# A change to a kernel

A Trainium2 kernel in Tile for eight cores. Each change is traced through the code before it is run; then its result is given, and at the end why.

## The inputs

From the reference program:

~~~python
D_MODEL = 2048
BATCH = 1
SEQ = 512
DEPTH = 1
POOL_WINDOWS = (2, 4, 8, 16)
N_POOL_GROUPS = len(POOL_WINDOWS)
POOL_GROUP_WIDTH = D_MODEL // 8
POOL_WIDTH = N_POOL_GROUPS * POOL_GROUP_WIDTH
HEAD_DIM = 128
N_HEADS = D_MODEL // (2 * HEAD_DIM)
ATTN_WIDTH = N_HEADS * HEAD_DIM
Q_BLOCK = 128
N_BRANCHES = 2
BRANCH_WIDTH = POOL_WIDTH
IN_WIDTH = POOL_WIDTH + 3 * ATTN_WIDTH + N_HEADS
N_EXPERTS = 16
N_EXPERT_GROUPS = 4
EXPERTS_PER_GROUP = N_EXPERTS // N_EXPERT_GROUPS
TOP_K = 2
D_EXPERT = D_MODEL // 2
DISPATCH_BLOCK = 128
N_MOD = 6
EPS = 1e-6
kernel_name = "hybrid_pool_fox_grouped_moe_adaln"
_drawn_inputs = setup_float32
def setup_float32(seed: int = 0) -> dict:
    key = jax.random.key(0)
    ks = jax.random.split(key, 20)
    nrm = jax.random.normal
    D = D_MODEL
    return {
        "x": nrm(ks[0], (BATCH, SEQ, D), jnp.float32),
        "c": nrm(ks[1], (BATCH, D), jnp.float32),
        "w_ada": nrm(ks[2], (DEPTH, D, N_MOD * D), jnp.float32) * (0.5 * D ** -0.5),
        "b_ada": 0.01 * nrm(ks[3], (DEPTH, N_MOD * D), jnp.float32),
        "norm_mix": 1.0 + 0.1 * nrm(ks[4], (DEPTH, D), jnp.float32),
        "norm_moe": 1.0 + 0.1 * nrm(ks[5], (DEPTH, D), jnp.float32),
        "w_in": nrm(ks[6], (DEPTH, D, IN_WIDTH), jnp.float32) * D ** -0.5,
        "b_forget": 3.0 + 0.5 * nrm(ks[7], (DEPTH, N_HEADS), jnp.float32),
        "w_pool": nrm(ks[8], (DEPTH, N_POOL_GROUPS, POOL_GROUP_WIDTH, POOL_GROUP_WIDTH), jnp.float32) * POOL_GROUP_WIDTH ** -0.5,
        "pool_scale": 1.0 + 0.1 * nrm(ks[9], (DEPTH, POOL_WIDTH), jnp.float32),
        "w_branch": nrm(ks[10], (DEPTH, N_BRANCHES, BRANCH_WIDTH, D), jnp.float32) * BRANCH_WIDTH ** -0.5,
        "w_gate": nrm(ks[11], (DEPTH, D, N_BRANCHES * D), jnp.float32) * D ** -0.5,
        "b_gate": 0.01 * nrm(ks[12], (DEPTH, N_BRANCHES * D), jnp.float32),
        "w_out": nrm(ks[13], (DEPTH, D, D), jnp.float32) * D ** -0.5,
        "w_router": nrm(ks[14], (D, N_EXPERTS), jnp.float32) * D ** -0.5,
        "b_router": 0.01 * nrm(ks[15], (N_EXPERTS,), jnp.float32),
        "w_exp_gate": nrm(ks[16], (DEPTH, N_EXPERTS, D, D_EXPERT), jnp.float32) * D ** -0.5,
        "w_exp_up": nrm(ks[17], (DEPTH, N_EXPERTS, D, D_EXPERT), jnp.float32) * D ** -0.5,
        "w_exp_down": nrm(ks[18], (DEPTH, N_EXPERTS, D_EXPERT, D), jnp.float32) * D_EXPERT ** -0.5,
        "norm_final": 1.0 + 0.1 * nrm(ks[19], (D,), jnp.float32),
    }
def setup_float32(seed=0):
    import zlib
    import numpy as np
    out = dict(_drawn_inputs(seed))
    spreads = {}
    factors = {'b_ada': 2.71, 'b_gate': 46.703, 'pool_scale': 2.769}
    for name, (base, spread) in spreads.items():
        noise = np.random.default_rng([zlib.crc32(name.encode()), seed]).standard_normal(out[name].shape)
        drawn = base * np.exp(spread * noise) if base else spread * noise
        out[name] = __import__('jax').numpy.asarray(drawn.astype(out[name].dtype))
    for name, factor in factors.items():
        out[name] = (out[name] * factor).astype(out[name].dtype)
    return out
def setup_inputs():
    return {k: jnp.asarray(v).astype(jnp.bfloat16) for k, v in setup_float32(0).items()}
~~~

## The kernel

This version passes the check below. Parts that the changes do not touch are left out, as marked.

~~~python
import numpy as np
import ml_dtypes
import concourse.bass as bass
from concourse import mybir
BF = mybir.dt.bfloat16
F32 = mybir.dt.float32
I32 = mybir.dt.int32
AF = mybir.ActivationFunctionType
OP = mybir.AluOpType
AX = mybir.AxisListType
GROUPS = [list(range(8))]
# ... lines 12 to 17 stand in the diff
        "c": (None, A8),
        "w_ada": (None, A8, None),
        "b_forget": (None, A8),
        "w_branch": (None, None, None, A8),
        "w_out": (None, A8, None),
        "w_exp_gate": (None, A8, None, None),
        "w_exp_up": (None, A8, None, None),
        "w_exp_down": (None, A8, None, None),
    }
# ... lines 27 to 48 stand in the diff
    pair = (tok(p)[:, None] == tok(p)[None, :]).astype(float)
    cf = np.concatenate([eye, tri, ones, pair], 1).astype(np.float32)
    pc = np.zeros((8, 560), np.float32)
    for r in range(8):
        w = 2 ** (r // 2 + 1)
        pc[r, :512] = 1.0 / np.minimum(np.arange(512) + 1, w)
# ... lines 55 to 58 left out
    return cb, cf, pc
def kernel(tc, ins, outs):
# ... lines 61 to 63 left out
    cb_d = nc.inline_tensor(cbn, name="cb_tab")
    cf_d = nc.inline_tensor(cfn, name="cf_tab")
    pc_d = nc.inline_tensor(pcn, name="pc_tab")
    pid = nc.sync.partition_id()
    V, S, G, PE = nc.vector, nc.scalar, nc.gpsimd, nc.tensor
    with tc.sbuf_pool(name="sb", bufs=1) as sb, tc.psum_pool(name="pmm", bufs=4) as pmm, \
            tc.psum_pool(name="ptr", bufs=2) as ptr, tc.psum_pool(name="psm", bufs=2) as psm:
        def T(name, shape, dt, off):
            return sb.tile(shape, dt, name=name, offset=int(off))
        def mm(shape=(128, 512), dt=F32):
            return pmm.tile(list(shape), dt, name="mm", tag="mm")
        def trp(shape, dt):
            return ptr.tile(list(shape), dt, name="tr", tag="tr")
        def sm(shape, dt=F32):
            return psm.tile(list(shape), dt, name="sm", tag="sm")
        slot = lambda s: 8 * K * s
        TMP = 0
        WB = 128 * K
# ... lines 82 to 103 stand in the diff
        def evac(dst, src, scale=None):
            evac_n[0] += 1
            if evac_n[0] % 2:
                if scale is None:
                    V.tensor_copy(dst, src)
                else:
                    V.tensor_scalar(dst, src, float(scale), None, OP.mult)
            else:
                if scale is None:
                    S.activation(dst, src, AF.Copy)
                else:
                    S.activation(dst, src, AF.Copy, scale=float(scale))
        def exchange(dst, src, **kw):
            with tc.collective(replica_groups=GROUPS, shared_outs=[dst], sems=1) as cc:
                (r,) = cc.sems
                inc = cc.remote_dma_broadcast_einops(dst, src, remote_sem=r, **kw)
                cc.wait_inc(r, inc, acquire=[dst])
        cc2 = C("cc2", [128, 2], BF)
        nc.sync.dma_start(out=cc2[:], in_=ins["c"][0].rearrange("(k p) -> p k", p=128))
        wA = T("wA", [128, 2, 4096], BF, slot(2))
# ... lines 124 to 137 stand in the diff
        nc.sync.dma_start(out=vecs[112:128, :], in_=ins["norm_moe"][0].rearrange("(j p) -> j p", p=128))
# ... lines 139 to 155 stand in the diff
        wu = T("wu", [128, 16, 128], BF, 64 * K + 4352 + 8192)
        win = ins["w_in"][0].rearrange("(k p) n -> p k n", p=128)
        load(wv[:, :, 128:136], win[:, :, 4096:4104])
        for hf in range(2):
            ks = slice(8 * hf, 8 * hf + 8)
# ... lines 161 to 194 stand in the diff
        cs = C("cs", [128, 2], F32)
        ct = C("ct", [128, 2], F32)
        chl = C("chl", [128, 2, 2], BF)
        S.activation(ct[:], cc2[:], AF.Tanh, scale=0.5)
        V.scalar_tensor_tensor(ct[:], ct[:], 1.0, cc2[:], OP.add, OP.mult)
        V.tensor_scalar(cs[:], ct[:], 0.5, None, OP.mult)
        V.tensor_copy(chl[:, :, 0], cs[:])
        V.tensor_tensor(chl[:, :, 1], cs[:], chl[:, :, 0], OP.subtract)
        def gemv(w, ncol, name, goff):
            ps = sm([128, ncol, 2])
            for b in range(ncol):
# ... lines 206 to 222 stand in the diff
        vT2 = C("vT2", [128, 32], F32)
        V.tensor_copy(vT2[:], vps2[:, 0:32])
        V.tensor_tensor(modA[:], modA[:], vT[:, 0:32], OP.add)
        a1 = C("a1", [128, 16], F32)
        V.scalar_tensor_tensor(a1[:], modA[:, 16:32], 1.0, vT[:, 96:112], OP.add, OP.mult)
        hT = T("hT", [128, 16, 512], BF, 81 * K)
        nhalf = C("nhalf", [128, 1], F32)
        G.memset(nhalf[:], -0.5)
# ... lines 231 to 238 stand in the diff
        for k in range(16):
            ps = trp([128, 512], BF)
            for t in range(4):
                PE.transpose(ps[:, t * 128:(t + 1) * 128], xt[t][:, k * 128:(k + 1) * 128], ident)
            if k % 2:
                V.tensor_scalar(hT[:, k, :], ps[:], a1[:, k:k + 1], modA[:, k:k + 1], OP.mult, OP.add)
            else:
                S.activation(hT[:, k, :], ps[:], AF.Identity, bias=modA[:, k:k + 1], scale=a1[:, k:k + 1])
        vps_ = [sm([128, 2, 136]) for _ in range(2)]
        for k in range(16):
            for t in range(4):
# ... lines 250 to 256 stand in the diff
        V.tensor_tensor(fl[:], fl[:], pc[:, 4:12].unsqueeze(1).to_broadcast([128, 4, 8]), OP.mult)
        z = C("z", [128, 4], F32)
        V.tensor_reduce(z[:], fl[:], axis=AX.X, op=OP.add)
        bff = C("bff", [128, 1], F32)
        V.tensor_copy(bff[:], bfg[:])
        V.tensor_scalar(z[:], z[:], bff[:], None, OP.add)
        az = C("az", [128, 4], F32)
        V.scalar_tensor_tensor(az[:], z[:], -1.0, z[:], OP.mult, OP.max)
        S.activation(az[:], az[:], AF.Exp, scale=-1.0)
        S.activation(az[:], az[:], AF.Ln, bias=1.0)
# ... lines 267 to 271 left out
        for t in range(3):
            V.tensor_tensor(lx[:, t + 1:t + 2], lx[:, t:t + 1], lf[:, t:t + 1], OP.add)
        fps = trp([128, 4], F32)
        PE.matmul(fps[:], lhsT=trif, rhs=lf[:], start=True, stop=False)
        PE.matmul(fps[:], lhsT=onesf, rhs=lx[:], start=False, stop=True)
        fb4 = T("fb4", [128, 4, 128], F32, TMP + 1 * K)
        fcol = C("fcol", [128, 4], F32)
        V.tensor_copy(fcol[:], fps[:])
        for t in range(4):
            V.tensor_scalar(fb4[:, t, :], onesf, fcol[:, t:t + 1], None, OP.mult)
# ... lines 282 to 288 left out
        for w_, dst, sc in ((wq, qT, 128.0 ** -0.5), (wk, kT, 1.0)):
# ... lines 290 to 297 left out
        Pb = [T(f"Pb{i}", [128, 128 * (i + 1)], BF, TMP + 13 * K + 256 * acc[i]) for i in range(4)]
        PT = [T(f"PT{i}", [128, 128 * (i + 1)], BF, TMP + 15 * K + 512 + 256 * acc[i]) for i in range(4)]
# ... lines 300 to 302 left out
        for i in range(4):
            n = (i + 1) * 128
            ps = mm()
            PE.matmul(ps[:, :n], lhsT=qT[:, i * 128:(i + 1) * 128], rhs=kT[:, :n], start=True, stop=False, skip_group_check=True)
            PE.matmul(ps[:, i * 128:n], lhsT=ident, rhs=mask, start=False, stop=True, skip_group_check=True)
            V.tensor_tensor(Sb[i][:, :n], ps[:, :n], Fb[:, :n], OP.subtract)
            V.tensor_reduce(mx[:, i:i + 1], Sb[i][:, :n], axis=AX.X, op=OP.max, negate=True)
            S.activation(Pb[i][:, :n], Sb[i][:, :n], AF.Exp, bias=mx[:, i:i + 1], accum_out=rs[:, i:i + 1])
            V.reciprocal(rs[:, i:i + 1], rs[:, i:i + 1])
            V.tensor_scalar(Pb[i][:, :n], Pb[i][:, :n], rs[:, i:i + 1], None, OP.mult)
            pt = trp([128, 512], BF)
            for j in range(i + 1):
                PE.transpose(pt[:, j * 128:(j + 1) * 128], Pb[i][:, j * 128:(j + 1) * 128], ident)
            V.tensor_copy(PT[i][:, :n], pt[:, :n])
        aps = mm()
        for i in range(4):
            for j in range(i + 1):
                PE.matmul(aps[:, i * 128:(i + 1) * 128], lhsT=vt[:, j, :], rhs=PT[i][:, j * 128:(j + 1) * 128],
                          start=(i == 0 and j == 0), stop=j == i, skip_group_check=True)
# ... lines 322 to 328 stand in the diff
        u0 = T("u0", [128, 528], F32, TMP + 21 * K)
        u1 = T("u1", [128, 528], F32, TMP + 21 * K + 2112)
        G.memset(u0[:, 0:16], 0.0)
        G.memset(u1[:, 0:16], 0.0)
        S.activation(u0[:, 16:528], ups[:], AF.Copy)
        V.tensor_tensor(u1[:, 16:528], u0[:, 16:528], u0[:, 15:527], OP.add)
        cur, nxt = u1, T("u2", [128, 528], F32, TMP + 21 * K + 4224)
        G.memset(nxt[:, 0:16], 0.0)
        for j in range(3):
            sh = 2 << j
            V.scalar_tensor_tensor(nxt[:, 16:528], cur[:, 16 - sh:528 - sh], pc[:, j:j + 1], cur[:, 16:528], OP.mult, OP.add)
            cur, nxt = nxt, cur
        V.tensor_tensor(cur[:, 16:528], cur[:, 16:528], invc[:], OP.mult)
        poT = T("poT", [128, 512], BF, TMP + 18 * K)
# ... lines 343 to 351 stand in the diff
            for dk in range(2):
# ... lines 353 to 359 stand in the diff
            for ci in range(2):
                for dk in range(2):
                    PE.matmul(ps[:, ci, :], lhsT=wpT[:, g, dk, ci * 128:(ci + 1) * 128], rhs=wb[0][:, 2 * g + dk, :],
                              start=(ci == 0 and dk == 0), stop=dk == 1, skip_group_check=True)
            evac(wp[:, 2 * g:2 * g + 2, :], ps[:])
        hb = C("hb", [128, 4], F32)
        V.tensor_scalar(hb[:], vT2[:, 16:20], 0.5, None, OP.mult)
        tg = [T(f"tg{i}", [128, 512], F32, 113 * K + 2 * K * i if i < 3 else TMP + 28 * K) for i in range(4)]
        for n in range(2):
            for m in range(2):
                ps = mm()
# ... lines 371 to 379 stand in the diff
        V.tensor_copy(mrow[:, 48:64], modB[:, 48:64])
# ... lines 381 to 464 stand in the diff
                PE.transpose(ps[:, b, :], h2[:, (4 * c + b) * 128:(4 * c + b + 1) * 128], identf)
            psv = ps[:].rearrange("p b (t h i) -> p h b t i", t=4, h=2)
            for h in range(2):
                dst = h2T[:, 4 * c:4 * c + 4, h, :].rearrange("p b (t i) -> p b t i", t=4)
                if h:
                    S.activation(dst, psv[:, h], AF.Copy)
                else:
                    V.tensor_copy(dst, psv[:, h])
        lg = sm([64, 16])
        n = 0
        for b in range(8):
            for h in range(2):
                PE.matmul(lg[:], lhsT=h2T[:, b, h, :],
# ... lines 478 to 483 left out
        S.activation(pr[:], lg[:], AF.Exp, bias=nm[:], accum_out=se[:])
        V.reciprocal(se[:], se[:])
        V.tensor_scalar(pr[:], pr[:], se[:], None, OP.mult)
        sel = C("sel", [64, 4, 4], F32)
        V.tensor_tensor(sel[:].rearrange("p a b -> p (a b)"), pr[:], brf[:], OP.add)
# ... lines 489 to 510 left out
        V.tensor_scalar(gmk[:], iota[0:64, 0:4], gif[:, 0:1], None, OP.is_equal)
        big = C("big", [64, 4], F32)
        V.tensor_scalar(big[:], gmk[:], 1.0, 1e30, OP.subtract, OP.mult)
        ms = C("ms", [64, 4, 4], F32)
        V.tensor_tensor(ms[:], sel[:], gmk[:].unsqueeze(2).to_broadcast([64, 4, 4]), OP.mult)
        V.tensor_tensor(ms[:], ms[:], big[:].unsqueeze(2).to_broadcast([64, 4, 4]), OP.add)
# ... lines 517 to 522 left out
        V.tensor_scalar(mk[:], iota[0:64, 0:16], gif[:, 0:1], None, OP.is_equal)
        V.tensor_scalar(mk2[:], iota[0:64, 0:16], gif[:, 1:2], None, OP.is_equal)
        V.tensor_tensor(mk[:], mk[:], mk2[:], OP.add)
        V.tensor_tensor(mk2[:], mk[:], pr[:], OP.mult)
        V.tensor_reduce(se[:], mk2[:], axis=AX.X, op=OP.add)
# ... lines 528 to 537 stand in the diff
        m8 = C("m8", [128, 2, 4], F32)
# ... lines 539 to 557 stand in the diff
            for e in range(2):
                V.tensor_scalar(Sel[:, t, e, :], iota, pos[:, e, t:t + 1], None, OP.is_equal)
# ... lines 560 to 570 stand in the diff
        for e in range(2):
            for j in range(4):
                seq += [("g", e, j), ("u", e, j)]
            for j in range(4):
                seq.append(("d", e, j))
# ... lines 576 to 602 stand in the diff
                for mq in range(4):
                    m = hf * 4 + mq
# ... lines 605 to 643 stand in the diff
~~~

## The check

Each version is built for the chip and then run in the instruction-level simulator with its race detector on. The run must end, and the outputs must be finite and agree with the reference within bounds. A version can fail by a data race, a semaphore race, a deadlock, NaN or inf, wrong values, a read of memory that it has not written, or a refusal by the build. The simulator fills memory that was never written with NaN and refuses most reads of bytes that still belong to an earlier tile. Tile gives a tile its slot at its first write; tiles of one tag take their slots in the order in which the code first writes them, while other ready work may be reordered; a deadlock over slots is found when the kernel is built.

## Change 1, to the kernel above

~~~diff
--- before.py
+++ after.py
@@ -12,6 +12,7 @@
 A8 = ("core_a", "core_b", "hbm")
 K = 1024
 CAP = 128
+OVERFLOW = False
 EPS = 1e-6
 def input_shard_spec():
     return {
@@ -27,22 +28,20 @@
 def _consts():
     p = np.arange(128)
     eye = np.eye(128)
-    E = np.zeros((128, 8, 128))
-    for t in range(4):
-        for h in range(2):
-            E[p, t * 2 + h, t * 32 + h * 16 + p % 16] = 1
+    E = np.zeros((128, 240))
+    E[p, 112 + p % 16] = 1
     mask = np.where(p[None, :] > p[:, None], -1e30, 0.0)
     ones = np.ones((128, 128))
     tri_strict = (p[:, None] < p[None, :]).astype(float)
     iota = np.broadcast_to(p[None, :], (128, 128)).astype(float)
-    hsel = np.zeros((128, 5, 128))
+    hsel = np.zeros((128, 6, 128))
     hp = (p // 16) % 2
-    for m in range(5):
+    for m, (v, half) in enumerate(((0, hp), (1, hp), (2, hp), (3, 0 * hp), (3, 0 * hp + 1), (4, hp))):
         for k in range(80):
-            hsel[k, m, :] = (k // 8 == 2 * m + hp)
+            hsel[k, m, :] = (k // 8 == 2 * v + half)
     maskj = (p[:, None] % 8 == np.arange(8)[None, :]).astype(float)
     cb = np.concatenate(
-        [eye, mask, ones, tri_strict, iota, E.reshape(128, -1), hsel.reshape(128, -1), maskj], 1
+        [eye, mask, ones, tri_strict, iota, E, hsel.reshape(128, -1), maskj], 1
     ).astype(ml_dtypes.bfloat16)
     tri = (p[:, None] <= p[None, :]).astype(float)
     tok = lambda a: (a // 32) * 16 + a % 16
@@ -82,22 +81,25 @@
         LA = 148 * K
         PB = 164 * K
         BC = 180 * K
-        X1 = 194 * K
-        co = [198 * K]
+        X1 = 198 * K
+        co = [202 * K]
         def C(name, shape, dt):
             n = int(np.prod(shape[1:])) * (4 if dt in (F32, I32) else 2)
             o = co[0]
             co[0] += (n + 31) // 32 * 32
             return T(name, shape, dt, o)
         prev = []
-        DEPTH = 3
-        def load(dst, src):
+        DEPTH = 2
+        def sync_dep(i, on, why):
+            tc.add_manual_dep(
+                i.ins, on.ins.name,
+                mybir.DependencyInfo(mybir.DependencyClass.Sync, mybir.DependencyReason.DATA), reason=why)
+        def load(dst, src, after=None):
             i = nc.sync.dma_start(out=dst, in_=src)
             if len(prev) >= DEPTH:
-                tc.add_manual_dep(
-                    i.ins, prev[-DEPTH].ins.name,
-                    mybir.DependencyInfo(mybir.DependencyClass.Sync, mybir.DependencyReason.DATA),
-                    reason="bound the loads in flight")
+                sync_dep(i, prev[-DEPTH], "bound the loads in flight")
+            if after is not None:
+                sync_dep(i, after, "leave the DMA engines to an exchange")
             prev.append(i)
             return i
         evac_n = [0]
@@ -124,14 +126,9 @@
         wada = ins["w_ada"][0].rearrange("(k p) n -> p k n", p=128)
         for q in range(4):
             load(wA[:, :, q * 1024:(q + 1) * 1024], wada[:, :, q * 1024:(q + 1) * 1024])
-        cb = C("cb", [128, 640 + 1024], BF)
-        nc.sync.dma_start(out=cb[:], in_=cb_d[:, 0:1664])
-        cb2 = T("cb2", [128, 648], BF, PB + 12 * K)
-        nc.sync.dma_start(out=cb2[:], in_=cb_d[:, 1664:2312])
+        cb = C("cb", [128, 640], BF)
+        load(cb[:], cb_d[:, 0:640])
         ident, mask, onesb, triS, iota = (cb[:, i * 128:(i + 1) * 128] for i in range(5))
-        Emat = cb[:, 640:1664].rearrange("p (q m) -> p q m", q=8)
-        hsel = cb2[:, 0:640].rearrange("p (m c) -> p m c", m=5)
-        maskj = cb2[:, 640:648]
         vecs = T("vecs", [128, 128], BF, 117 * K)
         nc.sync.dma_start(out=vecs[0:96, :], in_=ins["b_ada"][0].rearrange("(j p) -> j p", p=128))
         nc.sync.dma_start(out=vecs[96:112, :], in_=ins["norm_mix"][0].rearrange("(j p) -> j p", p=128))
@@ -139,17 +136,6 @@
         xt = [T(f"xt{t}", [128, 2048], BF, 4 * K * t) for t in range(4)]
         for t in range(4):
             load(xt[t][:], ins["x"][0, t * 128:(t + 1) * 128, :])
-        cf = C("cf", [128, 512], F32)
-        nc.sync.dma_start(out=cf[:], in_=cf_d[:, :])
-        identf, trif, onesf, pairf = (cf[:, i * 128:(i + 1) * 128] for i in range(4))
-        vec2 = T("vec2", [128, 128], BF, 117 * K + 256)
-        V.memset(vec2[:], 0.0)
-        nc.sync.dma_start(out=vec2[0:16, :], in_=ins["norm_final"].rearrange("(j p) -> j p", p=128))
-        for n in range(2):
-            nc.sync.dma_start(
-                out=vec2[16 + 2 * n:18 + 2 * n, :],
-                in_=ins["b_gate"][0, bass.ds(pid * 256 + n * 2048, 256)].rearrange("(j p) -> j p", p=128))
-        nc.sync.dma_start(out=vec2[20:28, :], in_=ins["pool_scale"][0].rearrange("(j p) -> j p", p=128))
         wv = T("wv", [128, 16, 136], BF, 64 * K)
         wq = T("wq", [128, 16, 128], BF, 64 * K + 4352)
         wk = T("wk", [128, 16, 128], BF, 64 * K + 4352 + 4096)
@@ -161,34 +147,57 @@
             load(wv[:, ks, 0:128], win[:, ks, bass.ds(pid * 128 + 3072, 128)])
             load(wq[:, ks, :], win[:, ks, bass.ds(pid * 128 + 1024, 128)])
             load(wk[:, ks, :], win[:, ks, bass.ds(pid * 128 + 2048, 128)])
+        cf = C("cf", [128, 512], F32)
+        load(cf[:], cf_d[:, :])
+        identf, trif, onesf, pairf = (cf[:, i * 128:(i + 1) * 128] for i in range(4))
         pc = C("pc", [128, 48], F32)
         nc.sync.dma_start(out=pc[:], in_=pc_d[bass.ds(pid, 1), 512:560].to_broadcast([128, 48]))
-        invc = T("invc", [128, 512], F32, TMP + 19 * K)
         bfg = C("bfg", [128, 1], BF)
         nc.sync.dma_start(out=bfg[:], in_=ins["b_forget"][0:1, :].to_broadcast([128, 1]))
-        load(wu[:], win[:, :, bass.ds(pid * 128, 128)])
+        vec2 = T("vec2", [128, 128], BF, 117 * K + 256)
+        V.memset(vec2[:], 0.0)
+        nc.sync.dma_start(out=vec2[0:16, :], in_=ins["norm_final"].rearrange("(j p) -> j p", p=128))
+        for n in range(2):
+            nc.sync.dma_start(
+                out=vec2[16 + 2 * n:18 + 2 * n, :],
+                in_=ins["b_gate"][0, bass.ds(pid * 256 + n * 2048, 256)].rearrange("(j p) -> j p", p=128))
+        nc.sync.dma_start(out=vec2[20:28, :], in_=ins["pool_scale"][0].rearrange("(j p) -> j p", p=128))
+        invc = T("invc", [128, 512], F32, TMP + 19 * K)
+        for hf in range(2):
+            ks = slice(8 * hf, 8 * hf + 8)
+            load(wu[:, ks, :], win[:, ks, bass.ds(pid * 128, 128)])
+        load(invc[:], pc_d[bass.ds(pid, 1), 0:512].to_broadcast([128, 512]))
         wg = T("wg", [128, 16, 2, 256], BF, 97 * K)
         wgs = ins["w_gate"][0].rearrange("(k p) n -> p k n", p=128)
         for n in range(2):
-            load(wg[:, :, n, :], wgs[:, :, bass.ds(pid * 256 + n * 2048, 256)])
+            for hf in range(2):
+                ks = slice(8 * hf, 8 * hf + 8)
+                load(wg[:, ks, n, :], wgs[:, ks, bass.ds(pid * 256 + n * 2048, 256)])
         wb = [T(f"wb{n}", [128, 8, 256], BF, WB + 4 * K * n) for n in range(2)]
         wbs = ins["w_branch"][0].rearrange("n (k p) c -> n p k c", p=128)
-        load(wb[0][:], wbs[0])
         wpl = T("wpl", [128, 4, 2, 256], BF, PB)
         load(wpl[:], ins["w_pool"][0].rearrange("g (a p) d -> p g a d", p=128))
-        load(wb[1][:], wbs[1])
+        load(wb[0][:], wbs[0])
         wB = T("wB", [128, 2, 8192], BF, slot(4))
         for q in range(8):
             load(wB[:, :, q * 1024:(q + 1) * 1024], wada[:, :, 4096 + q * 1024:4096 + (q + 1) * 1024])
+        load(wb[1][:], wbs[1])
         wo = T("wo", [128, 2, 2048], BF, WB + 12 * K)
-        load(wo[:], ins["w_out"][0].rearrange("(k p) n -> p k n", p=128))
+        for q in range(2):
+            load(wo[:, q, :], ins["w_out"][0, q * 128:(q + 1) * 128, :])
+        cb2 = T("cb2", [128, 776], BF, 122 * K)
+        load(cb2[:], cb_d[:, 880:1656])
+        hsel = cb2[:, 0:768].rearrange("p (m c) -> p m c", m=6)
+        maskj = cb2[:, 768:776]
+        cE = C("cE", [128, 240], BF)
+        nc.sync.dma_start(out=cE[:], in_=cb_d[:, 640:880])
         xo = T("xo", [128, 1024], BF, TMP + 30 * K)
         for t in range(4):
             for h in range(2):
                 nc.sync.dma_start(
                     out=xo[t * 32 + h * 16:t * 32 + h * 16 + 16, :],
                     in_=ins["x"][0, bass.ds(pid * 16 + t * 128, 16), h * 1024:(h + 1) * 1024])
-        wr = C("wr", [128, 16, 16], BF)
+        wr = T("wr", [128, 16, 16], BF, 119 * K)
         nc.sync.dma_start(out=wr[:], in_=ins["w_router"].rearrange("(k p) e -> p k e", p=128))
         br = C("br", [64, 16], BF)
         nc.sync.dma_start(out=br[:], in_=ins["b_router"].rearrange("(o e) -> o e", o=1).to_broadcast([64, 16]))
@@ -206,17 +215,17 @@
                 for kt in range(2):
                     PE.matmul(ps[:, b, :], lhsT=w[:, kt, b * 128:(b + 1) * 128], rhs=chl[:, kt, :],
                               start=kt == 0, stop=kt == 1)
-            part = C(name + "p", [128, ncol], F32)
+            part = T(name + "p", [128, ncol], F32, X1 + 2 * K + 256 + 4 * ncol * (ncol // 64))
             V.tensor_reduce(part[:], ps[:], axis=AX.X, op=OP.add)
             gat = T(name + "g", [128, 8, ncol], F32, goff)
             exchange(gat[:], part[:], repeat="R p f -> S p R f")
-            tot = C(name, [128, ncol], F32)
+            tot = T(name, [128, ncol], F32, X1 + 2 * K + 256 * (ncol // 64) + (512 if ncol == 64 else 0))
             V.tensor_reduce(tot[:], gat[:].rearrange("p r c -> p c r"), axis=AX.X, op=OP.add)
             return tot
         modA = gemv(wA, 32, "modA", 119 * K)
         vps = trp([128, 128], BF)
         PE.transpose(vps[:], vecs[:], ident)
-        vT = T("vT", [128, 128], F32, PB + 14 * K)
+        vT = T("vT", [128, 128], F32, 121 * K + 512)
         V.tensor_copy(vT[:], vps[:])
         vps2 = trp([128, 128], BF)
         PE.transpose(vps2[:], vec2[:], ident)
@@ -231,8 +240,12 @@
         ssq = C("ssq", [128, 4], F32)
         rst = C("rst", [128, 4], F32)
         scr = T("scr", [128, 2048], BF, 113 * K)
-        for t in range(4):
-            S.activation(scr[:], xt[t][:], AF.Square, accum_out=ssq[:, t:t + 1])
+        scr2 = T("scr2", [128, 2048], BF, PB)
+        for t in range(4):
+            if t % 2:
+                S.activation(scr[:], xt[t][:], AF.Square, accum_out=ssq[:, t:t + 1])
+            else:
+                V.tensor_tensor_reduce(scr2[:], xt[t][:], xt[t][:], 1.0, 0.0, OP.mult, OP.add, ssq[:, t:t + 1])
             V.tensor_scalar(rst[:, t:t + 1], ssq[:, t:t + 1], 1.0 / 2048, EPS, OP.mult, OP.add)
             G.tensor_tensor(rst[:, t:t + 1], rst[:, t:t + 1], nhalf[:], OP.pow)
             V.tensor_scalar(xt[t][:], xt[t][:], rst[:, t:t + 1], None, OP.mult)
@@ -250,7 +263,7 @@
                 PE.matmul(vps_[t // 2][:, t % 2, :], lhsT=hT[:, k, t * 128:(t + 1) * 128], rhs=wv[:, k, :],
                           start=(k == 0 and t % 2 == 0), stop=k == 15, skip_group_check=True)
         vt = T("vt", [128, 4, 128], BF, TMP)
-        fl = C("fl", [128, 4, 8], F32)
+        fl = T("fl", [128, 4, 8], F32, X1 + 3 * K + 512)
         for i in range(2):
             V.tensor_copy(fl[:, 2 * i:2 * i + 2, :], vps_[i][:, :, 128:136])
             S.activation(vt[:, 2 * i:2 * i + 2, :], vps_[i][:, :, 0:128], AF.Copy)
@@ -322,7 +335,6 @@
         V.tensor_copy(attT[:], aps[:])
         aga = T("aga", [128, 8, 512], BF, LA)
         exchange(aga[:], attT[:], repeat="R p f -> S p R f")
-        load_invc = nc.sync.dma_start(out=invc[:], in_=pc_d[bass.ds(pid, 1), 0:512].to_broadcast([128, 512]))
         ups = mm()
         for k in range(16):
             PE.matmul(ups[:], lhsT=wu[:, k, :], rhs=hT[:, k, :], start=k == 0, stop=k == 15)
@@ -343,9 +355,6 @@
         V.tensor_tensor(poT[:], cur[:, 16:528], u0[:, 16:528], OP.subtract)
         agp = T("agp", [128, 8, 512], BF, LA + 8 * K)
         exchange(agp[:], poT[:], repeat="R p f -> S p R f")
-        V_ps = vT2[:, 20:28]
-        for j in range(8):
-            V.tensor_scalar(wb[0][:, j, :], wb[0][:, j, :], V_ps[:, j:j + 1], None, OP.mult)
         wpT = T("wpT", [128, 4, 2, 256], BF, PB + 4 * K)
         for g in range(4):
             ps = trp([128, 512], BF)
@@ -353,7 +362,8 @@
                 for ci in range(2):
                     PE.transpose(ps[:, dk * 256 + ci * 128:dk * 256 + ci * 128 + 128],
                                  wpl[:, g, ci, dk * 128:(dk + 1) * 128], ident)
-            evac(wpT[:, g].rearrange("p a b -> p (a b)"), ps[:])
+            V.tensor_scalar(wpT[:, g, 0, :], ps[:, 0:256], vT2[:, 20 + 2 * g:21 + 2 * g], None, OP.mult)
+            S.activation(wpT[:, g, 1, :], ps[:, 256:512], AF.Copy, scale=vT2[:, 21 + 2 * g:22 + 2 * g])
         wp = T("wp", [128, 8, 256], BF, WB + 8 * K)
         for g in range(4):
             ps = mm([128, 2, 256])
@@ -371,9 +381,19 @@
                 for k in range(16):
                     PE.matmul(ps[:], lhsT=wg[:, k, n, m * 128:(m + 1) * 128], rhs=hT[:, k, :], start=k == 0, stop=k == 15)
                 S.activation(tg[2 * n + m][:], ps[:], AF.Tanh, bias=hb[:, 2 * n + m:2 * n + m + 1], scale=0.5)
+        mg = T("mg", [128, 2, 512], BF, TMP + 8 * K)
+        m0 = [T(f"m0{i}", [128, 512], F32, TMP + 10 * K + 4 * K * i) for i in range(2)]
+        m1 = [T(f"m1{i}", [128, 512], F32, TMP + 12 * K + 4 * K * i) for i in range(2)]
+        def branch(n, wsrc, ag, mt):
+            for m in range(2):
+                ps = mm()
+                for k in range(8):
+                    PE.matmul(ps[:], lhsT=wsrc[:, k, m * 128:(m + 1) * 128], rhs=ag[:, k, :], start=k == 0, stop=k == 7)
+                V.scalar_tensor_tensor(mt[m][:], tg[2 * n + m][:], 1.0, ps[:], OP.add, OP.mult)
+        branch(0, wp, agp, m0)
         modB = gemv(wB, 64, "modB", X1)
         V.tensor_tensor(modB[:], modB[:], vT[:, 32:96], OP.add)
-        mrow = T("mrow", [128, 80], F32, PB + 14 * K + 512)
+        mrow = T("mrow", [128, 80], F32, 120 * K)
         V.tensor_copy(mrow[:, 0:16], modB[:, 0:16])
         V.scalar_tensor_tensor(mrow[:, 16:32], modB[:, 32:48], 1.0, vT[:, 112:128], OP.add, OP.mult)
         V.tensor_copy(mrow[:, 32:48], modB[:, 16:32])
@@ -381,84 +401,89 @@
         V.tensor_copy(mrow[:, 64:80], vT2[:, 0:16])
         rps = trp([128, 128], F32)
         PE.transpose(rps[0:80, :], mrow[:], identf)
-        rT = T("rT", [80, 128], F32, PB + 15 * K)
+        rT = T("rT", [80, 128], F32, 120 * K + 512)
         V.tensor_copy(rT[:], rps[0:80, :])
-        rhi = T("rhi", [80, 128], BF, PB + 15 * K + 512)
-        rlo = T("rlo", [80, 128], BF, PB + 15 * K + 768)
+        rhi = T("rhi", [80, 128], BF, 121 * K)
+        rlo = T("rlo", [80, 128], BF, 121 * K + 256)
         V.tensor_copy(rhi[:], rT[:])
         V.tensor_tensor(rlo[:], rT[:], rhi[:], OP.subtract)
-        rx = [T(f"rx{i}", [80, 8, 128], BF, PB + 8 * K + 2 * K * i) for i in range(2)]
+        rx = [T(f"rx{i}", [80, 8, 128], BF, 124 * K + 2 * K * i) for i in range(2)]
         for i, src in enumerate((rhi, rlo)):
             V.tensor_tensor(rx[i][:], src[:].unsqueeze(1).to_broadcast([80, 8, 128]),
                             maskj[0:80, :].unsqueeze(2).to_broadcast([80, 8, 128]), OP.mult)
-        bcs = [T("ga", [128, 1024], BF, BC), T("a2", [128, 1024], F32, BC + 2 * K), T("b2", [128, 1024], F32, BC + 6 * K),
-               T("gm", [128, 1024], BF, BC + 10 * K), T("nf", [128, 1024], BF, BC + 12 * K)]
-        for m in range(5):
+        branch(1, wb[1], aga, m1)
+        for m in range(2):
+            V.tensor_tensor(mg[:, m, :], m0[m][:], m1[m][:], OP.add)
+        bcs = [T("ga", [128, 1024], F32, BC), T("a2", [128, 1024], F32, BC + 4 * K), T("b2", [128, 1024], F32, BC + 8 * K),
+               T("gm0", [128, 1024], BF, BC + 12 * K), T("gm1", [128, 1024], BF, BC + 14 * K), T("nf", [128, 1024], BF, BC + 16 * K)]
+        for m in range(6):
             for c in range(2):
                 ps = mm()
                 for i in range(2):
                     PE.matmul(ps[:], lhsT=hsel[0:80, m, :], rhs=rx[i][:].rearrange("k a b -> k (a b)")[:, c * 512:(c + 1) * 512],
                               start=i == 0, stop=i == 1)
                 evac(bcs[m][:, c * 512:(c + 1) * 512], ps[:])
-        ga, a2, b2, gm, nf = bcs
-        mg = T("mg", [128, 2, 512], BF, TMP + 8 * K)
-        m0 = [T(f"m0{i}", [128, 512], F32, TMP + 10 * K + 4 * K * i) for i in range(2)]
-        m1 = [T(f"m1{i}", [128, 512], F32, TMP + 12 * K + 4 * K * i) for i in range(2)]
-        for n, (wsrc, ag, mt) in enumerate(((wp, agp, m0), (wb[1], aga, m1))):
-            for m in range(2):
-                ps = mm()
-                for k in range(8):
-                    PE.matmul(ps[:], lhsT=wsrc[:, k, m * 128:(m + 1) * 128], rhs=ag[:, k, :], start=k == 0, stop=k == 7)
-                V.scalar_tensor_tensor(mt[m][:], tg[2 * n + m][:], 1.0, ps[:], OP.add, OP.mult)
-        for m in range(2):
-            V.tensor_tensor(mg[:, m, :], m0[m][:], m1[m][:], OP.add)
-        p1 = T("p1", [128, 4, 2048], BF, PB)
-        for t in range(4):
+        ga, a2, b2, gm0, gm1, nf = bcs
+        gmh = [gm0, gm1]
+        p1 = [T(f"p1{t}", [128, 2048], BF, PB + 4 * K * t) for t in range(4)]
+        l1 = [T(f"l1{t}", [128, 2048], BF, LA + 4 * K * t) for t in range(4)]
+        def exchange4(dst, src, fill):
+            with tc.collective(replica_groups=GROUPS, shared_outs=[d[:] for d in dst], sems=4) as cc:
+                for t in range(4):
+                    fill(t)
+                    inc = cc.remote_dma_broadcast_einops(dst[t][:], src[t][:], remote_sem=cc.sems[t],
+                                                         rearrange="R (S i) f -> S (R i) f", sizes={"i": 16})
+                for t in range(4):
+                    cc.wait_inc(cc.sems[t], inc, acquire=[dst[t][:]])
+        def fill1(t):
             for n in range(4):
                 ps = mm()
                 for k in range(2):
                     PE.matmul(ps[:], lhsT=mg[:, k, t * 128:(t + 1) * 128], rhs=wo[:, k, n * 512:(n + 1) * 512],
                               start=k == 0, stop=k == 1)
-                evac(p1[:, t, n * 512:(n + 1) * 512], ps[:], scale=0.5)
-        l1 = T("l1", [128, 4, 2048], BF, LA)
-        exchange(l1[:], p1[:], rearrange="R (S i) t f -> S (R i) t f", sizes={"i": 16})
-        def fold(land, dst_fn):
+                evac(p1[t][:, n * 512:(n + 1) * 512], ps[:], scale=0.5)
+        exchange4(l1, p1, fill1)
+        def fold(land, ps, first):
+            for q in range(8):
+                t, h = q // 2, q % 2
+                for c in range(2):
+                    PE.matmul(ps[c][:], lhsT=cE[:, 112 - 16 * q:240 - 16 * q],
+                              rhs=land[t][:, h * 1024 + c * 512:h * 1024 + (c + 1) * 512],
+                              start=first and q == 0, stop=q == 7)
+        x1 = T("x1", [128, 1024], F32, X1)
+        xa = T("xa", [128, 1024], F32, TMP + 24 * K)
+        fp = [mm() for _ in range(2)]
+        fold(l1, fp, True)
+        sq1 = T("sq1", [128, 1024], BF, TMP + 16 * K)
+        s1 = C("s1", [128, 2], F32)
+        for c in range(2):
+            sl = slice(c * 512, (c + 1) * 512)
+            V.tensor_tensor(x1[:, sl], fp[c][:], ga[:, sl], OP.mult)
+            last_add = V.tensor_tensor(x1[:, sl], x1[:, sl], xo[:, sl], OP.add)
+            S.activation(sq1[:, sl], x1[:, sl], AF.Square, accum_out=s1[:, c:c + 1])
+        for c in range(2):
+            sl = slice(c * 512, (c + 1) * 512)
+            V.tensor_tensor(xa[:, sl], x1[:, sl], a2[:, sl], OP.mult)
+        def rstd(s_, name):
+            ps = trp([128, 1], F32)
             for c in range(2):
-                ps = mm()
-                for q in range(8):
-                    t, h = q // 2, q % 2
-                    PE.matmul(ps[:], lhsT=Emat[:, q, :], rhs=land[:, t, h * 1024 + c * 512:h * 1024 + (c + 1) * 512],
-                              start=q == 0, stop=q == 7)
-                dst_fn(c, ps)
-        x1 = T("x1", [128, 1024], F32, X1)
-        def add_x1(c, ps):
-            sl = slice(c * 512, (c + 1) * 512)
-            V.tensor_tensor(x1[:, sl], ps[:], ga[:, sl], OP.mult)
-            V.tensor_tensor(x1[:, sl], x1[:, sl], xo[:, sl], OP.add)
-        fold(l1, add_x1)
-        def rstd(src, name, scr_off):
-            sq = T(name + "sq", [128, 1024], BF, scr_off)
-            s = C(name + "s", [128, 1], F32)
-            S.activation(sq[:], src[:], AF.Square, accum_out=s[:])
-            ps = trp([128, 1], F32)
-            PE.matmul(ps[:], lhsT=pairf, rhs=s[:], start=True, stop=True)
-            r = C(name + "r", [128, 1], F32)
+                PE.matmul(ps[:], lhsT=pairf, rhs=s_[:, c:c + 1], start=c == 0, stop=c == 1)
+            r = C(name, [128, 1], F32)
             V.tensor_scalar(r[:], ps[:], 1.0 / 2048, EPS, OP.mult, OP.add)
             G.tensor_tensor(r[:], r[:], nhalf[:], OP.pow)
             return r
-        r2 = rstd(x1, "n2", TMP + 16 * K)
+        r2 = rstd(s1, "r2")
         h2 = T("h2", [128, 1024], F32, TMP + 18 * K)
         h2b = T("h2b", [128, 1024], BF, TMP + 22 * K)
-        V.scalar_tensor_tensor(h2[:], x1[:], r2[:], a2[:], OP.mult, OP.mult)
-        V.tensor_tensor(h2[:], h2[:], b2[:], OP.add)
-        S.activation(h2b[:], h2[:], AF.Copy)
+        V.scalar_tensor_tensor(h2b[:], xa[:], r2[:], b2[:], OP.mult, OP.add)
+        last_h2 = V.scalar_tensor_tensor(h2[:], xa[:], r2[:], b2[:], OP.mult, OP.add)
         ha = T("ha", [128, 8, 1024], BF, LA)
         exchange(ha[:], h2b[:], repeat="R (q i) f -> S (R i) q f", sizes={"i": 16})
         wrf = T("wrf", [128, 16, 16], F32, TMP + 14 * K)
         G.tensor_copy(wrf[:], wr[:])
         brf = C("brf", [64, 16], F32)
         G.tensor_copy(brf[:], br[:])
-        h2T = T("h2T", [128, 8, 2, 64], F32, TMP + 24 * K)
+        h2T = T("h2T", [128, 8, 2, 64], F32, TMP + 10 * K)
         for c in range(2):
             ps = trp([128, 4, 128], F32)
             for b in range(4):
@@ -528,10 +553,10 @@
         V.reciprocal(se[:], se[:])
         gt = C("gt", [64, 16], F32)
         V.tensor_scalar(gt[:], mk2[:], se[:], None, OP.mult)
-        gall = C("gall", [128, 4, 16], F32)
+        gall = T("gall", [128, 4, 16], F32, WB + 19 * K)
         exchange(gall[:], gt[:], repeat="R (t i) e -> S (R i) t e", sizes={"i": 16})
         go = C("go", [128, 2, 4], F32)
-        gtmp = C("gtmp", [128, 4, 16], F32)
+        gtmp = T("gtmp", [128, 4, 16], F32, WB + 19 * K + 256)
         for e in range(2):
             V.tensor_tensor(gtmp[:], gall[:], pc[:, 12 + 16 * e:28 + 16 * e].unsqueeze(1).to_broadcast([128, 4, 16]), OP.mult)
             V.tensor_reduce(go[:, e, :], gtmp[:], axis=AX.X, op=OP.add)
@@ -539,19 +564,21 @@
         V.tensor_scalar(m8[:], go[:], 0.0, None, OP.is_gt)
         m8b = C("m8b", [128, 2, 4], BF)
         V.tensor_copy(m8b[:], m8[:])
-        mxb = C("mxb", [128, 2, 4], BF)
+        mxb = C("mxb", [128, 2, 5], BF)
         V.memset(mxb[:, :, 0:1], 0.0)
-        for t in range(3):
+        for t in range(4):
             V.tensor_tensor(mxb[:, :, t + 1], mxb[:, :, t], m8b[:, :, t], OP.add)
-        pps = sm([128, 8])
-        PE.matmul(pps[:], lhsT=triS, rhs=m8b[:].rearrange("p a b -> p (a b)"), start=True, stop=False)
-        PE.matmul(pps[:], lhsT=onesb, rhs=mxb[:].rearrange("p a b -> p (a b)"), start=False, stop=True)
+        pps = sm([128, 2, 5])
+        PE.matmul(pps[:], lhsT=onesb, rhs=mxb[:], start=True, stop=False, skip_group_check=True)
+        PE.matmul(pps[:, :, 0:4], lhsT=triS, rhs=m8b[:], start=False, stop=True, skip_group_check=True)
         pos = C("pos", [128, 2, 4], F32)
-        V.scalar_tensor_tensor(pos[:].rearrange("p a b -> p (a b)"), pps[:], 1.0, m8[:].rearrange("p a b -> p (a b)"), OP.add, OP.mult)
+        V.scalar_tensor_tensor(pos[:], pps[:, :, 0:4], 1.0, m8[:], OP.add, OP.mult)
         V.tensor_scalar(pos[:], pos[:], -1.0, None, OP.add)
-        Sel = T("Sel", [128, 4, 2, 128], BF, BC + 2 * K)
-        SeW = T("SeW", [128, 4, 2, 128], BF, BC + 4 * K)
-        ScT = T("ScT", [128, 2, 4, 128], BF, BC + 6 * K)
+        cnt = C("cnt", [1, 2], I32)
+        V.tensor_copy(cnt[:], pps[0:1, :, 4])
+        Sel = T("Sel", [128, 4, 2, 128], BF, BC)
+        SeW = T("SeW", [128, 4, 2, 128], BF, BC + 2 * K)
+        ScT = T("ScT", [128, 2, 4, 128], BF, BC + 4 * K)
         hg = C("hg", [128, 2, 4], F32)
         V.tensor_scalar(hg[:], go[:], 0.5, None, OP.mult)
         for t in range(4):
@@ -560,11 +587,6 @@
         for t in range(4):
             for e in range(2):
                 V.tensor_scalar(SeW[:, t, e, :], iota, pos[:, e, t:t + 1], hg[:, e, t:t + 1], OP.is_equal, OP.mult)
-        for e in range(2):
-            ps = trp([128, 512], BF)
-            for t in range(4):
-                PE.transpose(ps[:, t * 128:(t + 1) * 128], SeW[:, t, e, :], ident)
-            evac(ScT[:, e].rearrange("p a b -> p (a b)"), ps[:])
         order = [15, 4, 5, 6, 7, 8, 9, 12, 13, 10, 11, 14, 0, 1, 2, 3]
         wgt, wut, wdt = {}, {}, {}
         seq = []
@@ -576,27 +598,25 @@
         srcs = {"g": ins["w_exp_gate"], "u": ins["w_exp_up"], "d": ins["w_exp_down"]}
         for i, (kind, e, j) in enumerate(seq):
             off = slot(order[i % 16])
+            after = {4: last_add, 5: last_h2}.get(i)
             if kind == "d":
                 t_ = T(f"w{kind}{e}{j}", [128, 2, 2048], BF, off)
                 wdt[e, j] = t_
-                load(t_[:], srcs[kind][0, e, 256 * j:256 * (j + 1), :].rearrange("(k p) n -> p k n", p=128))
+                src = srcs[kind][0, e, 256 * j:256 * (j + 1), :].rearrange("(k p) n -> p k n", p=128)
+                for q in range(2):
+                    load(t_[:, q, :], src[:, q, :], after)
             else:
                 t_ = T(f"w{kind}{e}{j}", [128, 16, 256], BF, off)
                 (wgt if kind == "g" else wut)[e, j] = t_
-                load(t_[:], srcs[kind][0, e, :, 256 * j:256 * (j + 1)].rearrange("(k p) n -> p k n", p=128))
-        XT = T("XT", [128, 16, 2, 128], BF, WB)
+                src = srcs[kind][0, e, :, 256 * j:256 * (j + 1)].rearrange("(k p) n -> p k n", p=128)
+                for q in range(2):
+                    load(t_[:, 8 * q:8 * q + 8, :], src[:, 8 * q:8 * q + 8, :], after)
         hav = ha[:].rearrange("p (t h) f -> p t (h f)", t=4)
-        for d in range(8):
-            ps = mm([128, 2, 256])
-            for dd in range(2):
-                for t in range(4):
-                    PE.matmul(ps[:, dd, :], lhsT=hav[:, t, (2 * d + dd) * 128:(2 * d + dd + 1) * 128],
-                              rhs=Sel[:, t].rearrange("p a b -> p (a b)"),
-                              start=(dd == 0 and t == 0), stop=t == 3, skip_group_check=True)
-            evac(XT[:, 2 * d:2 * d + 2].rearrange("p a b c -> p a (b c)"), ps[:])
-        ys = []
-        for e in range(2):
-            H = T(f"H{e}", [128, 8, 128], BF, BC + 8 * K if e == 0 else TMP_H(BC))
+        p2 = [T(f"p2{t}", [128, 2048], BF, PB + 4 * K * t) for t in range(4)]
+        for t in range(4):
+            G.memset(p2[t][:], 0.0)
+        def hidden(e, xT, hoff, nm_):
+            H = T("H" + nm_, [128, 8, 128], BF, hoff)
             for hf in range(2):
                 ag_ = mm([128, 4, 128])
                 au_ = mm([128, 4, 128])
@@ -605,39 +625,105 @@
                     for (w_, dst) in ((wgt, ag_), (wut, au_)):
                         for k in range(16):
                             PE.matmul(dst[:, mq, :], lhsT=w_[e, m // 2][:, k, (m % 2) * 128:(m % 2) * 128 + 128],
-                                      rhs=XT[:, k, e, :], start=(k == 0 and mq == 0), stop=k == 15, skip_group_check=True)
-                th = T(f"th{e}{hf}", [128, 4, 128], F32, WB + 16 * K)
+                                      rhs=xT[:, k, :], start=(k == 0 and mq == 0), stop=k == 15, skip_group_check=True)
+                th = T(f"th{nm_}{hf}", [128, 4, 128], F32, WB + 16 * K)
                 S.activation(th[:], ag_[:], AF.Tanh, scale=0.5)
                 V.scalar_tensor_tensor(th[:], th[:], 1.0, ag_[:], OP.add, OP.mult)
                 V.tensor_tensor(H[:, hf * 4:hf * 4 + 4, :], th[:], au_[:], OP.mult)
-            y = T(f"y{e}", [128, 2048], BF, WB + 8 * K + 4 * K * e)
+            return H
+        def down(e, H, yoff, nm_):
+            y = T("y" + nm_, [128, 2048], BF, yoff)
             for n in range(4):
                 ps = mm()
                 for k in range(8):
                     PE.matmul(ps[:], lhsT=H[:, k, :], rhs=wdt[e, k // 2][:, k % 2, n * 512:(n + 1) * 512],
                               start=k == 0, stop=k == 7)
-                evac(y[:, n * 512:(n + 1) * 512], ps[:])
-            ys.append(y)
-        p2 = T("p2", [128, 4, 2048], BF, PB)
-        for t in range(4):
+                V.tensor_tensor(y[:, n * 512:(n + 1) * 512], ps[:], gmh[n // 2][:, (n % 2) * 512:(n % 2) * 512 + 512], OP.mult)
+            return y
+        def overflow(e, b):
+            nm_ = f"o{e}{b}"
+            po_ = T("po" + nm_, [128, 4], F32, BC + 3 * K)
+            V.tensor_scalar(po_[:], pos[:, e, :], float(-CAP * b), None, OP.add)
+            so = T("so" + nm_, [128, 4, 128], BF, BC)
+            sw = T("sw" + nm_, [128, 4, 128], BF, BC + 1 * K)
+            st = T("st" + nm_, [128, 4, 128], BF, BC + 2 * K)
+            for t in range(4):
+                V.tensor_scalar(so[:, t, :], iota, po_[:, t:t + 1], None, OP.is_equal)
+                V.tensor_scalar(sw[:, t, :], iota, po_[:, t:t + 1], hg[:, e, t:t + 1], OP.is_equal, OP.mult)
+            ps = trp([128, 512], BF)
+            for t in range(4):
+                PE.transpose(ps[:, t * 128:(t + 1) * 128], sw[:, t, :], ident)
+            V.tensor_copy(st[:].rearrange("p a b -> p (a b)"), ps[:])
+            xo_ = T("xT" + nm_, [128, 16, 128], BF, WB + 4 * K * e)
+            for d in range(4):
+                ps = mm([128, 4, 128])
+                for dd in range(4):
+                    for t in range(4):
+                        PE.matmul(ps[:, dd, :], lhsT=hav[:, t, (4 * d + dd) * 128:(4 * d + dd + 1) * 128], rhs=so[:, t, :],
+                                  start=(dd == 0 and t == 0), stop=t == 3, skip_group_check=True)
+                V.tensor_copy(xo_[:, 4 * d:4 * d + 4, :], ps[:])
+            H = hidden(e, xo_, BC + 6 * K + 2 * K * e, nm_)
+            y = down(e, H, WB + 12 * K if e == 0 else WB, nm_)
+            for t in range(4):
+                for n in range(4):
+                    ps = mm()
+                    PE.matmul(ps[:], lhsT=st[:, t, :], rhs=y[:, n * 512:(n + 1) * 512], start=True, stop=True)
+                    sl = slice(n * 512, (n + 1) * 512)
+                    V.tensor_tensor(p2[t][:, sl], ps[:], p2[t][:, sl], OP.add)
+        cnts = []
+        for e in range(2):
+            cnts.append(nc.values_load(
+                cnt[0:1, e:e + 1], engines=(mybir.EngineType.PE, mybir.EngineType.DVE, mybir.EngineType.Activation),
+                min_val=0, max_val=512))
+        XT = [T(f"XT{e}", [128, 16, 128], BF, WB + 4 * K * e) for e in range(2)]
+        for d in range(8):
+            ps = mm([128, 2, 256])
+            for dd in range(2):
+                for t in range(4):
+                    PE.matmul(ps[:, dd, :], lhsT=hav[:, t, (2 * d + dd) * 128:(2 * d + dd + 1) * 128],
+                              rhs=Sel[:, t].rearrange("p a b -> p (a b)"),
+                              start=(dd == 0 and t == 0), stop=t == 3, skip_group_check=True)
+            V.tensor_copy(XT[0][:, 2 * d:2 * d + 2, :], ps[:, :, 0:128])
+            S.activation(XT[1][:, 2 * d:2 * d + 2, :], ps[:, :, 128:256], AF.Copy)
+        for e in range(2):
+            ps = trp([128, 512], BF)
+            for t in range(4):
+                PE.transpose(ps[:, t * 128:(t + 1) * 128], SeW[:, t, e, :], ident)
+            evac(ScT[:, e].rearrange("p a b -> p (a b)"), ps[:])
+        ys = []
+        for e in range(2):
+            H = hidden(e, XT[e], BC + 6 * K + 2 * K * e, f"m{e}")
+            ys.append(down(e, H, WB + 8 * K + 4 * K * e, f"m{e}"))
+            if OVERFLOW:
+                with tc.If(cnts[e] > CAP):
+                    overflow(e, 1)
+                    with tc.If(cnts[e] > 2 * CAP):
+                        overflow(e, 2)
+                        with tc.If(cnts[e] > 3 * CAP):
+                            overflow(e, 3)
+        def fill2(t):
             for n in range(4):
                 ps = mm()
                 for e in range(2):
                     PE.matmul(ps[:], lhsT=ScT[:, e, t, :], rhs=ys[e][:, n * 512:(n + 1) * 512], start=e == 0, stop=e == 1)
-                evac(p2[:, t, n * 512:(n + 1) * 512], ps[:])
-        l2 = T("l2", [128, 4, 2048], BF, LA)
-        exchange(l2[:], p2[:], rearrange="R (S i) t f -> S (R i) t f", sizes={"i": 16})
-        tm = T("tm", [128, 1024], F32, WB)
-        def add_x2(c, ps):
+                sl = slice(n * 512, (n + 1) * 512)
+                V.tensor_tensor(p2[t][:, sl], ps[:], p2[t][:, sl], OP.add)
+        l2 = [T(f"l2{t}", [128, 2048], BF, LA + 4 * K * t) for t in range(4)]
+        exchange4(l2, p2, fill2)
+        fq = [mm() for _ in range(2)]
+        for c in range(2):
+            PE.matmul(fq[c][:], lhsT=identf, rhs=x1[:, c * 512:(c + 1) * 512], start=True, stop=False)
+        fold(l2, fq, False)
+        sq2 = T("sq2", [128, 1024], BF, WB)
+        s2_ = C("s2_", [128, 2], F32)
+        for c in range(2):
+            S.activation(sq2[:, c * 512:(c + 1) * 512], fq[c][:], AF.Square, accum_out=s2_[:, c:c + 1])
+        r3 = rstd(s2_, "r3")
+        ob = T("ob", [128, 1024], BF, WB + 2 * K)
+        for c in range(2):
             sl = slice(c * 512, (c + 1) * 512)
-            V.tensor_tensor(tm[:, sl], ps[:], gm[:, sl], OP.mult)
-            V.tensor_tensor(x1[:, sl], x1[:, sl], tm[:, sl], OP.add)
-        fold(l2, add_x2)
-        r3 = rstd(x1, "n3", WB + 4 * K)
-        ob = T("ob", [128, 1024], BF, WB + 6 * K)
-        V.scalar_tensor_tensor(ob[:], x1[:], r3[:], nf[:], OP.mult, OP.mult)
+            V.scalar_tensor_tensor(ob[:, sl], fq[c][:], r3[:], nf[:, sl], OP.mult, OP.mult)
         oa = T("oa", [128, 8, 1024], BF, PB)
         exchange(oa[:], ob[:], repeat="R (q i) f -> S (R i) q f", sizes={"i": 16})
         nc.sync.dma_start(out=out[0].rearrange("(t p) c -> p t c", p=128), in_=oa[:].rearrange("p (t h) f -> p t (h f)", t=4))
-def TMP_H(bc):
-    return bc
+        print("C bytes", co[0] - 202 * K)
~~~

### Trace

1. The hunks, in order.
 - Constants: E becomes a 240-column band, hsel gets 6 selectors, and OVERFLOW is added.
 - Layout: X1 moves to 198K, the C area starts at 202K, and load depth drops from 3 to 2 with an optional extra dependency.
 - Loads: cb shrinks, cf, vec2 and invc move, wu, wg and wo are split, cb2 goes to 122K, cE is new, and wr goes to 119K.
 - gemv: part and tot leave the C area for X1. vT goes to 121K+512.
 - Squares: a new scr2 at PB. fl moves to X1.
 - Pool scale moves from wb[0] onto wpT. The branches are split around modB. mrow, rT, rhi, rlo and rx go to 120K–128K.
 - bcs has 6 tiles. p1, l1, p2 and l2 become four tiles each, sent by exchange4 with four semaphores.
 - fold keeps its sums in PSUM. The norm is split per half, and h2T goes to TMP+10K.
 - Routing: mxb and pps get 5 columns, and cnt is new.
 - Experts: split loads, hidden/down helpers, overflow code behind a false flag, and a final fold onto x1.

2. Constant offsets. cb columns: five 128-wide tables make 640, E is 240 (640..880), hsel is 6*128 = 768 (880..1648), and maskj is 8 (to 1656). The slices `cb_d[:, 0:640]`, `640:880` and `880:1656` match. For q = 0 the fold slice is 112:240, whose ones sit at relative column p%16. For q = 3 it is 64:192, so they sit at 48 + p%16. For q = 7 it is 0:128, giving 112 + p%16. The old E placed them at t*32 + h*16 + p%16 = 16q + p%16, so the numbers agree.

3. hsel. Row block k//8 == 2v + half selects among the 80 columns of mrow, which are rows after its transpose: gate, scale, shift, gm and norm_final are v = 0..4. gm0 takes half 0 and gm1 half 1 for every partition, so y carries full columns 0..1023 and 1024..2047, as `gmh[n // 2]` uses them. Values agree.

4. Pool scale. The old code scaled row j*128+p of wb[0] by vT2[:, 20+j]. The new code scales wpT on its dk partitions, where j = 2g+dk. `20 + 2 * g` and `21 + 2 * g` match. It is the same contraction index, so the product is unchanged apart from rounding.

5. The fixed areas above 113K, in bytes. tg0..2 take 113K–119K. vecs and vec2 take 117K..117K+512 and are read before tg2. wr is [128,16,16] bf16 = 512 B at 119K..119K+512. modAg is `gat = T(name + "g", [128, 8, ncol], F32, goff)` with ncol 32 and goff `119 * K`: 8*32*4 = 1024 B, so 119K..120K. wr lies wholly inside modAg.

6. Are the lifetimes of wr and modAg disjoint? In code order, `nc.sync.dma_start(out=wr[:], ...)` comes before `modA = gemv(wA, 32, "modA", 119 * K)`. wr is read only by `G.tensor_copy(wrf[:], wr[:])`, far below, after the h2 exchange. So modAg is first written between the write and the read of wr. In the old kernel wr stood in the C area, so this overlap is new.

7. What if wr takes its bytes first? The wr load names no tile but wr and is not in the `load` chain, so nothing printed makes it wait for modA. modAg can take 119K only when wr is released, that is after wrf is copied. wrf is 16*16*4 = 1024 B at TMP+14K, so 14K..15K. xt[3] holds 12K..16K. Its transposes go through the "tr" tag with 2 slots, each freed by `V.tensor_scalar(hT[:, k, :], ps[:], a1..., modA...)` or its ScalarE twin. These need modA, which reduces modAg. So modAg waits for wr, wr for wrf, wrf for xt[3], and xt[3] for modA: a ring.

8. Could wrf be written before xt[3] holds those bytes? Then wrf stays until the router matmuls, which need h2T, hence x1 and hT, hence xt[3]. xt[3] would wait for wrf, which is again a ring.

9. Could modAg be written before wr? That would need the wr load to be held back until after the modA exchange. The sync queue has work that stalls: invc (19K..21K) and xo (30K..32K) lie in wA's 16K..32K and wait for gemv's matmuls. If the queue were kept in strict order, wr would come behind them and might lose to modAg. The statement on slots says that other ready work may be reordered, and the wr load is ready early with lower code position than gemv. This escape is possible but no line creates it.

10. scr2 against wpl. wpl is 4*2*256*2 = 4096 B at PB; scr2 is 2048*2 = 4096 B at PB. `load(wpl[:], ...)` comes first in code; scr2 is written by `V.tensor_tensor_reduce(scr2[:], ...)` later, and wpl is read later still in the wpT transposes. Those use the "tr" tag, whose tiles come in code order behind the sixteen tiles of the xt transposes. These need rst, hence ssq[:, 0], hence scr2. If wpl takes PB first, this is a second ring. Here the chain of loads offers relief: wpl is behind invc, which waits for wA's release, so scr2 may get PB first once xt has landed. This ring is therefore schedule dependent.

11. Evidence on order of first writes. In the old kernel wrf, at 14K, was ready early by data too, and Pb overlaps it (TMP+13K..15.5K). A scheduler that gave wrf its bytes ahead of Pb would have locked that kernel. Since it passed, early code position evidently weighs in who takes bytes. That favours wr over modAg, and wpl over scr2.

12. X1: modBg takes X1..X1+2K; modA 2K..2K+128, part 2K+256, modB's part 2K+512, modB 2K+768..3K, fl 3K+512. Disjoint; x1 comes after all are read.

13. PSUM. fp holds two of four "mm" slots with no other mm() before it is consumed; fq likewise. In exchange4 each fill uses one mm slot per n and evacuates it. No ring there.

14. exchange4 semaphores: `sems=4`, each `cc.sems[t]` receives one broadcast and has one wait with the same `inc`. Four tiles, four semaphores, so no sharing.

15. Routing. Column 4 of mxb is the sum over the four blocks, so the ones matmul gives the counts. The second matmul adds to columns 0..3 with start=False on bits already set. cnt reads PSUM on VectorE, which is legal. The overflow code is not traced while `OVERFLOW = False`.

16. C area. The shown tiles sum to about 5.7 KiB from 202K, near the 208 KiB that the Trainium skill's SBUF page gives as usable. Further tiles stand on left-out lines, so the total cannot be closed.

17. Weighing. The wr/modAg ring is met first: modA is the first exchange, and every data-consistent order with wr ahead of modAg closes on itself. The wpl/scr2 ring adds a second chance. Only a schedule that delays wr past modAg escapes. The forecast is a slot deadlock when the kernel is built.

Verdict before the run: it deadlocks (chance of passing: 21 in 100).

### Result

The version deadlocked.

~~~text
concourse.bass_interp.DeadlockException: Deadlock detected!
Tile modAg_271 (needed by I-273, InstRemoteDMABroadcastHostgenTriggerAnt from kernel.py::119) is waiting for a slot of tag 'offset=121856 bytes=1024 bufs=1 align_bytes=32' of pool 'sb' (bufs=1); live tiles on the bytes of that tag's free slots: wr_192.
Tile scr2_296 (needed by I-297, InstCustomDveAnt from kernel.py::248) is waiting for a slot of tag 'offset=167936 bytes=4096 bufs=1 align_bytes=32' of pool 'sb' (bufs=1); all of that tag's slots are held by wpl_163.
If the tiles on a line above must be live at the same time, raise bufs= for their tag or give some of them another tag.
If tiles on the same bytes must be live at the same time, give one of them other bytes, for example with offset= or a larger ring window.
Core 0, ins I-275, InstRemoteDMABroadcastHostgenTriggerAnt from kernel.py::121 deadlocked waiting for instruction I-273, InstRemoteDMABroadcastHostgenTriggerAnt from kernel.py::119 to complete in instruction I-275
Core 0, ins I-276, InstRemoteWaitInc from kernel.py::122 deadlocked waiting for instruction I-275, InstRemoteDMABroadcastHostgenTriggerAnt from kernel.py::121 to complete in instruction I-276
Core 0, ins I-276, InstRemoteWaitInc from kernel.py::122 deadlocked waiting for instruction I-273, InstRemoteDMABroadcastHostgenTriggerAnt from kernel.py::119 to start in instruction I-276
Core 0, ins I-278, InstTensorReduce from kernel.py::223 deadlocked waiting for instruction I-276, InstRemoteWaitInc from kernel.py::122 to complete in instruction I-278
Core 0, ins I-287, InstTensorTensor from kernel.py::234 deadlocked waiting for instruction I-278, InstTensorReduce from kernel.py::223 to complete in instruction I-287
Core 0, ins I-289, InstTensorScalarPtr from kernel.py::236 deadlocked waiting for instruction I-287, InstTensorTensor from kernel.py::234 to complete in instruction I-289
[cut]
~~~

## Trying a fix

Steps 5 to 8 found modAg_271 waiting for wr_192: offset 121856 is 119K, 1024 bytes. Step 10 found scr2_296 waiting for wpl_163: offset 167936 is PB, 4096 bytes. Each later tile needs bytes of its own: 80K+256 for wr, BC for scr2.

~~~diff
--- before.py
+++ after.py
@@ -198,5 +198,5 @@
                     out=xo[t * 32 + h * 16:t * 32 + h * 16 + 16, :],
                     in_=ins["x"][0, bass.ds(pid * 16 + t * 128, 16), h * 1024:(h + 1) * 1024])
-        wr = T("wr", [128, 16, 16], BF, 119 * K)
+        wr = T("wr", [128, 16, 16], BF, 80 * K + 256)
         nc.sync.dma_start(out=wr[:], in_=ins["w_router"].rearrange("(k p) e -> p k e", p=128))
         br = C("br", [64, 16], BF)
@@ -241,5 +241,5 @@
         rst = C("rst", [128, 4], F32)
         scr = T("scr", [128, 2048], BF, 113 * K)
-        scr2 = T("scr2", [128, 2048], BF, PB)
+        scr2 = T("scr2", [128, 2048], BF, BC)
         for t in range(4):
             if t % 2:
~~~

wu ends at 82176, which is 80K+256, and hT begins at 81K, so the 512 bytes of wr fit in that gap of 768. Slot 10 is loaded only after wrf has copied wr. BC stays empty until ga, so scr2 holds nobody up. Both rings open. Left-out attention tiles might meet invc, now loaded early, and the C area or the new collective with four semaphores could show a hidden fault. Chance of passing: 72 in 100.

The patched version passed the check.

The run confirms that the new offsets for `wr` and `scr2` open both rings, though it tested the two moves only together and not on a chip. The new bytes are not private: `wr` lies in slot 10 and `scr2` under `ga`, but at other times. That `BC` is empty until `ga` also rests on left-out lines. "Each later tile" is false of `wr`: its load precedes the gemv that writes `modAg`. The patch cures the fault and gives up only two offsets. The forecast's worry about left-out attention tiles and `invc` was a guess, and no such fault appeared.

## Why change 1 failed

The order of first writes decides the case: of tiles placed by offset that overlap, Tile keeps the first writes in program order, and each waits for the last use of the tiles written earlier on its bytes. The load of `wr` stands before the write of `modAg`, and the load of `wpl` before the write of `scr2`. A reader that itself needs the later tile's result therefore closes a ring. Before the change `wr` stood in the C area and `scr2` did not exist, while `modAg` and `wpl` already had these bytes.

On a chip. The build stops while the instructions are being ordered, so no program exists and nothing reaches a chip.

The trace in hindsight. The forecast was right, and by the real cause. Step 7 and the ring in step 10 decided it. Step 10 is false where it calls that ring schedule dependent: the load of `wpl` comes first in the code, so `scr2` cannot get PB first. The relief that it gives is false too: with `DEPTH = 2` a load waits for the load two before it, so the chain leads from `wpl` through two `wg` loads (`n` = 1 and `n` = 0, both with `hf` = 0) to the second `wu` half and misses `invc`. Step 9 is false where it calls its escape possible, and step 17 where it leaves room for it: however late the load of `wr` is issued, `modAg` waits behind it. The patched version has neither ring.

Step 16 is false where it says "about 5.7 KiB" of shown C tiles: with 32-byte rounding, the printed `C(...)` calls add to 5,280 bytes. Step 11 inferred the scheduler's priority from a pass, and its Pb range rests on the left-out `acc`.

To carry over. When a change makes a preloaded tile share fixed bytes with another buffer that is first written after the tile and before the tile's last read, follow the tile's last reader back through its own output bytes and pool tags: if that reader needs the other buffer's result, put the load later in the code than that buffer's first write, so that it waits for that buffer's last read, or use other bytes for either.
